# A change to a kernel

A Trainium2 kernel in raw Bass. Each change is traced through the code before it is run; then its result is given, and at the end why.

## The inputs

From the reference program:

~~~python
D_MODEL = 1024
BATCH = 1
SEQ = 512
DEPTH = 2
PLE_DIM = 256
HEAD_DIM = 64
SB_WIDTH = D_MODEL // 4
SB_HEADS = SB_WIDTH // HEAD_DIM
MLA_WIDTH = D_MODEL // 2
MLA_HEADS = MLA_WIDTH // HEAD_DIM
MLA_NOPE_DIM = 64
MLA_ROPE_DIM = 32
MLA_V_DIM = HEAD_DIM
MLA_Q_RANK = 384
MLA_KV_RANK = 256
CONV_WIDTH = D_MODEL // 4
CONV_K = 3
MIX_WIDTH = SB_WIDTH + MLA_WIDTH + CONV_WIDTH
IN_SIZES = (SB_WIDTH, SB_WIDTH, SB_WIDTH,
            MLA_Q_RANK, MLA_KV_RANK, MLA_ROPE_DIM,
            CONV_WIDTH, CONV_WIDTH, CONV_WIDTH)
IN_WIDTH = sum(IN_SIZES)
D_FF = 2816
Q_BLOCK = 128
ROPE_BASE = 10000.0
EPS = 1e-6
NEG_INF = -1e30
N_HEADS_A = 12
N_KV_A = 4
IDX_HEADS = 8
IDX_DIM = 64
IDX_ROPE_DIM = 32
TOPK_MAX = 256
DIL_PATTERNS = ((128, 1), (512, 4), (2048, 16))
HEADS_PER_DIL = 4
N_MEM_HEADS = 4
MEM_TOKENS = 256
D_FF_2 = ((8 * D_MODEL // 3 + 255) // 256) * 256
BLK = 128
ROPE_THETA = 10000.0
NEG = -1e30
A_IN = sum(A_SIZES)
B_IN = sum(B_SIZES)
def setup_inputs(seed=0):
    out = dict(first_inputs(seed))
    for name, value in second_inputs(seed + 1).items():
        if name != "x":
            out[name + "_2"] = value
    return out
def setup_inputs(seed=0):
    import zlib
    import numpy as np
    out = dict(_drawn_inputs(seed))
    spreads = {}
    factors = {'g_mla_q': 6.565,
     'g_mla_kv': 4.512,
     'g_ple_pre': 3.488,
     'l0_norm_mix_2': 7.922,
     'l0_norm_mem_2': 8.0,
     'l0_norm_ffn_2': 7.766,
     'l1_norm_mix_2': 8.0,
     'l1_norm_mem_2': 22.373,
     'l1_norm_ffn_2': 21.551}
    for name, (base, spread) in spreads.items():
        noise = np.random.default_rng([zlib.crc32(name.encode()), seed]).standard_normal(out[name].shape)
        drawn = base * np.exp(spread * noise) if base else spread * noise
        out[name] = __import__('jax').numpy.asarray(drawn.astype(out[name].dtype))
    for name, factor in factors.items():
        out[name] = (out[name] * factor).astype(out[name].dtype)
    return out
~~~

## The kernel

This version passes the check below. Parts that the changes do not touch are left out, as marked.

~~~python
from contextlib import ExitStack, contextmanager
import numpy as np
import concourse.bass as bass
from concourse import mybir
P = 128
D, S, DEPTH = 1024, 512, 2
KD = D // P
QB = S // P
PLE = 256
HD = 64
FF = 2816
KF = FF // P
QR, KVR = 384, 256
KQ, KKV = QR // P, KVR // P
MH, NOPE, ROPE = 8, 64, 32
MQ = NOPE + ROPE
# ... lines 17 to 25 left out
TILES = 8
DOWN = (8, 8, KF - 16)
UP_PIECES, DOWN_PIECES = 2 * KF, 3 * KD
FFN_PIECES = UP_PIECES + DOWN_PIECES
IN_A, IN_DSA, IN_DIL = 18, 18, 20
LAYER_PIECES = 2 * FFN_PIECES + IN_A + MH + KD + 2 + KD
PIECES = DEPTH * LAYER_PIECES + (IN_DSA + 4 + KD + FFN_PIECES) + (IN_DIL + 4 + KD // 2 + FFN_PIECES)
# ... lines 33 to 37 left out
NW = W_INV + 3
C_ID, C_TRI, C_ONEN, C_PMLA, C_PFULL, C_PIDX = range(0, 6 * P, P)
NC_F = 6 * P
M_CAUSAL, M_STRICT, M_DIL16, M_BAND = 0, P, 2 * P, 3 * P
# ... lines 42 to 47 stand in the diff
PI_C = float(TWO_PI - PI_A - PI_B)
ROUND = 12582912.0
class Counts:
    def __init__(self, engine, credit, trips):
# ... lines 52 to 59 left out
    def full(self, s, k=1):
        self.items[s.name] = self.items.get(s.name, 0) + k
        return self._value(s) + self.credit.get(s.name, 0)
    def room(self, s, k=1):
        self.items[s.name] = self.items.get(s.name, 0) + k
        return self._value(s)
    def now(self, s):
        return self._value(s) + self.credit.get(s.name, 0)
    @contextmanager
    def loop(self, n):
        self.calls += 1
        key = (str(self.e.engine), self.calls)
        self.e.nop(nofuse=True)
        with self.e.Fori(0, n) as i:
            before = dict(self.items)
            self.loops.append((i, self.trips.get(key, {})))
            yield i
            self.loops.pop()
        per = {s: v - before.get(s, 0) for s, v in self.items.items()}
        self.trips[key] = per
        for s, v in per.items():
            self.items[s] = before.get(s, 0) + n * v
def program(nc, A, trips):
# ... lines 83 to 89 left out
    def sb(name, shape, dt=F32, offset=None):
        n = int(np.prod(shape[1:])) * (2 if dt == BF16 else 4)
        o = region(-(-n // 32) * 32) if offset is None else offset
        return nc.alloc_sbuf_tensor_at(name, list(shape), dt, offset=o)
    KB = 1024
    X = sb("X", [P, KD, S])
    HH = sb("HH", [P, KD, S], F32R)
    HL = sb("HL", [P, KD, S], F32R)
    raw = sb("raw", [P, 2, TILES * P])
    WH = sb("WH", [P, 2, TILES * P], F32R)
    WL = sb("WL", [P, 2, TILES * P], F32R)
# ... lines 101 to 106 stand in the diff
    TL = sb("TL", [P, S], offset=TLo)
    Yo = region(16 * KB)
    Y = sb("Y", [P, KD, S], offset=Yo)
    GS, US = Y[:, 0:2], Y[:, 2:4]
    cf = sb("cf", [P, NC_F])
    mb = sb("mb", [P, NM], BF16)
    identb = sb("identb", [P, P], BF16)
    VALL = sb("VALL", [P, DEPTH * NV + NW])
    VL = sb("VL", [P, NV])
    tabM = sb("tabM", [P, 2, S])
# ... lines 117 to 123 stand in the diff
    HIDH = sb("HIDH", [P, KF, S], F32R, offset=ar)
    HIDL = sb("HIDL", [P, KF, S], F32R, offset=ar + KF * 2 * KB)
    PROJ = sb("PROJ", [P, 20, S], offset=ar)
    QM = sb("QM", [P, MH, S], offset=ar + 40 * KB)
# ... lines 128 to 136 left out
    VT = sb("VT", [P, 3, QB, 4 * HD], offset=ar + 76 * KB)
    VTM = VT[:, 0:2].rearrange("p a b c -> p (a b c)").rearrange("p (b c) -> p b c", b=QB)
    VMEM = sb("VMEM", [P, MB, 4 * HD], offset=TLo)
    PH = sb("PH", [P, 2, S], F32R, offset=ar + 40 * KB)
    PL = sb("PL", [P, 2, S], F32R, offset=ar + 44 * KB)
    PRAW = sb("PRAW", [P, 2, S], offset=ar + 48 * KB)
    NRAW = sb("NRAW", [P, KD, MEM], offset=Yo)
    PR = sb("PR", [P, 2, 2 * S], offset=Yo)
    PRT = sb("PRT", [P, 2, 2 * S], offset=Yo + 8 * KB)
    SBE = sb("SBE", [P, 2, S], offset=Yo)
    SBL = sb("SBL", [P, 10 * P], offset=Yo + 4 * KB)
    SBW = sb("SBW", [P, 10 * P], offset=Yo + 9 * KB)
    MRAW = sb("MRAW", [P, NM], offset=ar)
    POSI = sb("POSI", [P, 2, S], I32, offset=ar + 20 * KB)
    PA, PB, PC, PD = (ctx.enter_context(nc.psum_tensor(f"ps{x}", [P, 2, S], F32)) for x in "ABCD")
    MS_Y, MS_X = PD[:, 0], PD[:, 1]
    credit = {}
    def sem(name, start=0):
        credit[name] = start
        return ctx.enter_context(nc.semaphore(name))
    landed = [sem("w_landed0"), sem("w_landed1")]
    w_hi = sem("w_hi")
    w_split = sem("w_split", 2)
    piece_used = sem("piece_used", 2)
    consts_in = sem("consts_in")
    consts_ok = sem("consts_ok")
    vec_ok = sem("vec_ok")
    dve_step = sem("dve_step")
    act_step = sem("act_step")
# ... lines 166 to 171 stand in the diff
    gs_ready, sg_ready, hf_ready, hidh_ready, hid_ready = map(sem, ("gs_ready", "sg_ready", "hf_ready", "hidh_ready", "hid_ready"))
    gu_free = sem("gu_free", 2)
    yb_ready = sem("yb_ready")
    pj_done = sem("pj_done", 2)
    vt_ready, vt_done = sem("vt_ready"), sem("vt_done", 2)
    z_ready, zl_ready, zsp_ready, e_ready, w_ready = map(sem, ("z_ready", "zl_ready", "zsp_ready", "e_ready", "w_ready"))
    sbo_ready = sem("sbo_ready")
    cv_ready = sem("cv_ready")
    oh_ready, ol_ready = sem("oh_ready"), sem("ol_ready")
# ... lines 181 to 184 left out
    s_ready, nm_ready, p_exp, p_norm, pt_ready, pv_done = map(sem, ("s_ready", "nm_ready", "p_exp", "p_norm", "pt_ready", "pv_done"))
    pt_done = sem("pt_done", 2)
# ... lines 187 to 190 left out
    p_in, p_ready = sem("p_in"), sem("p_ready")
# ... lines 192 to 194 left out
    ident, tri, onen = cf[:, C_ID:C_ID + P], cf[:, C_TRI:C_TRI + P], cf[:, C_ONEN:C_ONEN + P]
    W_AT = DEPTH * NV
    w_col = lambda c: VALL[:, W_AT + c:W_AT + c + 1]
    v_col = lambda c: VL[:, c:c + 1]
# ... lines 199 to 215 left out
    def dil_rows():
        for h in range(4):
            r, c = slice(64 * (h % 2), 64 * (h % 2) + 64), h // 2
            for b in range(QB):
# ... lines 220 to 222 left out
                segs = [(q[0], k[0], band, 0, 0, S), (q[1], k[1], mb[:, M_CAUSAL:M_CAUSAL + P], S, S, P),
# ... lines 224 to 227 left out
    def mem_rows(first_q):
        for h in range(4):
            r = slice(64 * (h % 2), 64 * (h % 2) + 64)
            for b in range(QB):
                yield h, PROJ[r, first_q + h // 2, b * P:(b + 1) * P], \
                    [(KVM[r, h // 2, :], None, 0, 0, MEM)], \
                    [VMEM[:, j, h * HD:(h + 1) * HD] for j in range(MB)], slice(b * P, (b + 1) * P)
# ... lines 235 to 242 stand in the diff
        return [(g, min(4, len(values) - g)) for g in range(0, len(values), 4)]
    def rope_list(which):
        if which == "mla":
            return [(PROJ[:, 17], P, tabM, C_PMLA)] + [(QM[:, h], MQ, tabM, C_PMLA) for h in range(MH)]
        if which == "dsa":
            return [(PROJ[:, c], P, tabI, C_PIDX) for c in range(10, 15)] + \
# ... lines 249 to 269 left out
    def _(sp):
# ... lines 271 to 275 left out
        for k in range(KD):
            sp.wait_ge(yb_ready, DEPTH * KD + k + 1)
            sp.dma_start(A["out"][k], Y[:, k]).then_inc(out_done, 16)
        sp.wait_ge(out_done, 16 * KD)
    @block.gpsimd
    def _(pool):
        n = Counts(pool, credit, trips)
# ... lines 283 to 321 stand in the diff
                    output_room(normed)
                    for q, tiles in enumerate(DOWN):
                        pe.wait_ge(w_split, n.full(w_split))
                        piece((3 * j + q) % 2, PC[:, j], HIDH[:, 8 * q:], HIDL[:, 8 * q:], tiles, q == 0, q == 2)
            if normed:
                mean_square_y()
        def output_room(normed):
            if normed:
                pe.wait_ge(ysq_ready, n.room(ysq_ready))
            else:
                pe.wait_ge(x_ready, n.full(x_ready) - 2)
# ... lines 333 to 355 stand in the diff
            pe.wait_ge(pt_done, n.now(pt_done))
            for v, (src, dst) in enumerate(v_list(which)):
                pe.wait_ge(vt_done, n.room(vt_done))
                bank = PC[:, v % 2]
                for b, s in enumerate(src):
                    t = pe.transpose(bank[:, b * P:(b + 1) * P], s, ident)
                t.then_inc(vt_ready, 1)
        def stick_breaking():
# ... lines 364 to 370 left out
            def r(u):
                h, b = SB_UNITS[u]
                pe.wait_ge(zsp_ready, n.full(zsp_ready))
                for k in range(b, QB):
                    o = sb_bank(b)[:, (k - b) * P:]
                    mm = pe.matmul(o, tri if k == b else onen, SBL[:, sb_at(k):sb_at(k) + sb_w(k)], start=False,
                                   stop=k == QB - 1, skip_group_check=True)
                mm.then_inc(e_ready, 1)
            def pv(h):
                pe.wait_ge(w_ready, w_base + QB * (h + 1))
                for b in range(QB):
                    o = PD[64 * (h % 2):64 * (h % 2) + 64, h // 2, b * P:S]
                    mm = pe.matmul(o, VT[:, 0, b, h * HD:(h + 1) * HD], SBW[:, sb_at(b):sb_at(b) + sb_w(b)],
# ... lines 384 to 406 left out
        def turn(which):
            pe.wait_ge(vt_done, n.now(vt_done))
            pe.wait_ge(pt_done, n.now(pt_done))
            for v, (src, rows, tab, perm) in enumerate(rope_list(which)):
                pe.wait_ge(rot_done, n.room(rot_done))
                j = v % 2
                pe.matmul(PC[0:rows, j], cf[0:rows, perm:perm + rows], src[0:rows], start=True, stop=True).then_inc(rot_ready, 1)
        def attend(which):
            rows = RAN[which]()
            pe.wait_ge(rot_done, n.now(rot_done))
            pe.wait_ge(vt_done, n.now(vt_done))
            pe.wait_ge(ol_ready, n.now(ol_ready))
            exp_base, out_base = n.now(p_exp), n.now(ol_ready)
# ... lines 420 to 459 stand in the diff
            pe.wait_ge(ol_ready, n.now(ol_ready))
            pe.wait_ge(pt_done, n.now(pt_done))
            with n.loop(KD // 2):
                for j in range(2):
                    output_room(normed)
                    pe.wait_ge(w_split, n.full(w_split))
# ... lines 466 to 468 left out
        def memory_heads():
            squares(KD, MEM, out=PB[:, 0])
            pe.wait_ge(ch_ready, n.full(ch_ready, KD))
            pe.wait_ge(cl_ready, n.full(cl_ready, KD))
            for c in range(4):
                pe.wait_ge(pj_done, n.room(pj_done))
                pe.wait_ge(w_split, n.full(w_split))
# ... lines 476 to 485 stand in the diff
            n.full(ol_ready, 4)
            mla_heads()
            pe.wait_ge(mla_done, n.now(mla_done))
            turn("mla")
            to_tokens("mla")
# ... lines 491 to 509 stand in the diff
            turn(kind)
            to_tokens(kind)
            if kind == "dsa":
                pe.wait_ge(vt_done, n.room(vt_done))
# ... lines 514 to 530 left out
            else:
                pe.wait_ge(ol_ready, n.now(ol_ready))
                pe.wait_ge(pt_done, n.now(pt_done))
                with n.loop(KD // 4):
                    for j in range(4):
                        output_room(False)
# ... lines 537 to 545 stand in the diff
        def load(dst, src, s):
            act.dma_start(dst, src).then_inc(s, 16)
        act.sem_inc(ysq_ready, 2)
        act.sem_inc(vt_done, 2)
        load(X[:], A["x"], consts_in)
        load(VALL[:], A["vec"], consts_in)
        load(cf[:], A["cf"], consts_in)
        load(MRAW[:], A["mask"], consts_in)
        load(POSI[:, 0], A["pos"], consts_in)
        load(POSI[:, 1], A["pos2"], consts_in)
        def rstd(src, out, size, ready, extra=0.0, w=S):
            act.activation(TL[:, 0:w], src[:, 0:w], ACT.Ln, scale=-1.0 / size, bias=epsc[:, 0:1]).then_inc(act_step, 1)
            act.wait_ge(act_step, n.full(act_step))
            act.activation(out[:, 0:w], TL[:, 0:w], ACT.Exp, scale=-0.5, bias=0.0 if not extra else lnsc[:, 0:1]).then_inc(ready, 1)
        def pre_norm(gain, first=False):
            for k in range(KD):
                if not first:
# ... lines 563 to 571 stand in the diff
            if layer is not None:
                act.nop(nofuse=True)
                load(PRAW[:], A["p"][bass.ds(layer, 1)].rearrange("a p c n -> p (a c) n"), p_in)
            rstd(MS_Y, RY, D, ry_ready)
            pre_norm(gain)
        def squares(chunks, bank, size, out, extra=0.0, w=S):
            for k, c in enumerate(chunks):
                act.wait_ge(sq_used, n.room(sq_used))
                act.activation(SQ[:, k % 2, 0:w], c, ACT.Square).then_inc(sq_ready, 1)
# ... lines 581 to 586 stand in the diff
                    act.activation(GS[:, j], GS[:, j], ACT.Silu).then_inc(sg_ready, 1)
# ... lines 588 to 593 stand in the diff
                return
            with n.loop(KD // 2) as i:
                for j in range(2):
                    output(i, j, PC[:, j], 3)
        def output(i, j, src, pieces):
            act.wait_ge(piece_used, n.full(piece_used, pieces))
# ... lines 600 to 603 left out
        def to_tokens(which):
            for v, (src, dst) in enumerate(v_list(which)):
                act.wait_ge(vt_ready, n.full(vt_ready))
                bank = PC[:, v % 2, 0:len(src) * P].rearrange("p (b c) -> p b c", c=P)
                act.activation(dst, bank, ACT.Copy).then_inc(vt_done, 1)
        def stick_breaking():
# ... lines 610 to 628 left out
                    weight(u - 1)
            act.wait_ge(sbo_ready, n.full(sbo_ready))
            for c in range(2):
                act.activation(HH[:, c], PD[:, c], ACT.Copy).then_inc(oh_ready, 1)
# ... lines 633 to 657 stand in the diff
                act.wait_ge(tab_arg, n.full(tab_arg))
# ... lines 659 to 664 stand in the diff
            ffn()
            residual(lambda k: v_col(V_PRE_MIX + k))
            n.full(piece_used, IN_A)
            act.wait_ge(pj_done, n.full(pj_done, IN_A))
# ... lines 669 to 680 left out
            with n.loop(KD // 2) as i:
                for j in range(2):
                    output(i, j, PC[:, j], 1)
            residual(lambda k: v_col(V_PRE2 + k))
            ffn()
            residual(lambda k: v_col(V_PRE_PLE + k), layer)
            act.wait_ge(p_in, n.full(p_in, 16))
# ... lines 688 to 693 stand in the diff
                    act.activation(T[:, j], T[:, j], ACT.Sigmoid).then_inc(sg_ready, 1)
                    act.wait_ge(yb_ready, n.full(yb_ready))
# ... lines 696 to 701 stand in the diff
            n.full(piece_used, pieces + 4)
            act.wait_ge(pj_done, n.full(pj_done, pieces))
            load(NRAW[:], A["mem"], mem_in)
# ... lines 705 to 710 stand in the diff
                act.activation(NH[:, k], NRAW[:, k], ACT.Copy, scale=w_col((W_MEM0 if kind == "dsa" else W_MEM1) + k)).then_inc(ch_ready, 1)
            n.full(pj_done, 4)
            to_tokens("mem")
            to_tokens(kind)
            if kind == "dsa":
# ... lines 716 to 730 left out
    def _(dve):
# ... lines 732 to 736 left out
        def step(ins):
            ins.then_inc(dve_step, 1)
            dve.wait_ge(dve_step, n.full(dve_step))
        def low_part(k, gain):
            dve.wait_ge(hh_ready, n.full(hh_ready))
            dve.scalar_tensor_tensor(out=HL[:, k], in0=X[:, k], scalar=gain(k), in1=HH[:, k],
                                     op0=ALU.mult, op1=ALU.subtract).then_inc(hl_ready, 1)
# ... lines 744 to 756 stand in the diff
                    if per[j]:
                        dve.wait_ge(piece_used, n.full(piece_used, per[j]))
                    else:
# ... lines 760 to 765 stand in the diff
        def clear_sum():
            step(dve.memset(YSS[:], 0.0))
        def add_squares(j):
            dve.wait_ge(ysq_ready, n.full(ysq_ready))
            dve.tensor_tensor(YSS[:], YSS[:], SQ[:, j], ALU.add).then_inc(yss_step, 1)
            dve.wait_ge(yss_step, n.full(yss_step))
        def ffn(normed=True):
            dve.wait_ge(rs_ready, n.full(rs_ready))
            with n.loop(KF // 2) as i:
                for j in range(2):
                    dve.wait_ge(piece_used, n.full(piece_used))
                    dve.tensor_tensor(GS[:, j], PA[:, j], RS[:], ALU.mult).then_inc(gs_ready, 1)
                    dve.wait_ge(piece_used, n.full(piece_used))
                    dve.tensor_tensor(US[:, j], PB[:, j], RS[:], ALU.mult).then_inc(gu_free, 1)
                    dve.wait_ge(gu_free, n.full(gu_free))
                    dve.wait_ge(sg_ready, n.full(sg_ready))
                    dve.tensor_tensor(US[:, j], US[:, j], GS[:, j], ALU.mult).then_inc(hf_ready, 1)
                    dve.wait_ge(hidh_ready, n.full(hidh_ready))
                    m = bass.ds(2 * i + j, 1)
                    dve.tensor_tensor(HIDL[:, m].rearrange("p a n -> p (a n)"), US[:, j],
                                      HIDH[:, m].rearrange("p a n -> p (a n)"), ALU.subtract).then_inc(hid_ready, 1)
            if normed:
                n.full(piece_used, DOWN_PIECES)
                outputs()
        def outputs():
            clear_sum()
            with n.loop(KD // 2):
# ... lines 793 to 803 stand in the diff
                dve.wait_ge(zl_ready, n.full(zl_ready))
                if u >= QB and u % QB == 0:
                    dve.wait_ge(e_ready, e_base + u)
                dve.scalar_tensor_tensor(out=SBL[:, sb_at(b):sb_at(b) + sb_w(b)], in0=sb_bank(b), scalar=0.0,
                                         in1=SBE[:, u % 2, 0:sb_w(b)], op0=ALU.max, op1=ALU.add).then_inc(zsp_ready, 1)
# ... lines 809 to 814 left out
        def low_of(src, c):
            dve.wait_ge(oh_ready, n.full(oh_ready))
            dve.tensor_tensor(HL[:, c], src, HH[:, c], ALU.subtract).then_inc(ol_ready, 1)
# ... lines 818 to 853 left out
        def share_key():
            dve.wait_ge(rot_done, n.now(rot_done))
            dve.wait_ge(mla_done, n.now(mla_done))
            for h in range(MH):
                ins = dve.tensor_copy(PROJ[NOPE:MQ, h], PROJ[NOPE:MQ, 17])
# ... lines 859 to 878 stand in the diff
                w = (b + 1) * P
                dve.wait_ge(lr_ready, n.full(lr_ready))
                if h == 0:
                    ins = dve.tensor_scalar(score[b][:], T[:, i % 2, 0:w], WIT[:, b, h:h + 1], None, ALU.mult)
                else:
                    ins = dve.scalar_tensor_tensor(out=score[b][:], in0=T[:, i % 2, 0:w], scalar=WIT[:, b, h:h + 1],
# ... lines 885 to 913 left out
        for ins in (dve.memset(epsc[:], EPS), dve.memset(lnsc[:], float(np.log(MQ ** -0.5))),
                    dve.tensor_copy(mb[:], MRAW[:]), dve.tensor_copy(identb[:], ident),
                    dve.tensor_copy(POS2[:], POSI[:, 1]), dve.tensor_copy(RY[:], POSI[:, 0])):
# ... lines 917 to 924 left out
        with n.loop(DEPTH) as layer:
# ... lines 926 to 947 left out
            dve.tensor_tensor(PL[:], PRAW[:], PH[:], ALU.subtract).then_inc(p_ready, 1)
            n.full(p_ready)
            for m in range(KD):
                done = piece_used if m % 4 == 3 else part_done
                dve.wait_ge(done, n.full(done))
                dve.tensor_copy(PROJ[:, m], PA[:, m % 2]).then_inc(pj_done, 1)
# ... lines 954 to 968 stand in the diff
            s = HD ** -0.5
            for first, count, scale in (((0, 6, s), (6, 10, 1.0), (16, 2, s)) if kind == "dsa" else
                                        ((0, 2, s), (2, 4, 1.0), (6, 2, s), (8, 4, 1.0), (12, 2, s), (14, 4, 1.0), (18, 2, s))):
                evacuate(first, count, scale)
# ... lines 973 to 977 left out
                dve.scalar_tensor_tensor(out=NL[:, k], in0=NRAW[:, k], scalar=w_col((W_MEM0 if kind == "dsa" else W_MEM1) + k),
                                         in1=NH[:, k], op0=ALU.mult, op1=ALU.subtract).then_inc(cl_ready, 1)
# ... lines 980 to 996 left out
def constants():
# ... lines 998 to 1011 left out
    q, key = k[:, None], k[None, :]
# ... lines 1013 to 1019 left out
def tiles(w, m, width=P):
    return w[:, m * P:m * P + width].reshape(-1, P, width).transpose(1, 0, 2)
def weight_stream(a):
# ... lines 1023 to 1031 left out
    def ffn(gate, up, down):
        for m in range(KF):
            put(tiles(gate, m))
            put(tiles(up, m))
        for m in range(KD):
            t = tiles(down, m)
            for q in range(3):
                put(t[:, 8 * q:8 * q + DOWN[q]])
# ... lines 1040 to 1066 left out
    cols = np.concatenate([np.arange(h * HD, (h + 1) * HD) for h in order])
# ... lines 1068 to 1095 left out
def vectors(a, inv):
    cols = lambda g: np.asarray(g).reshape(-1, P).T
# ... lines 1098 to 1129 left out
~~~

## The check

Each version is built for the chip and then run in the instruction-level simulator with its race detector on. The run must end, and the outputs must be finite and agree with the reference within bounds. A version can fail by a data race, a semaphore race, a deadlock, NaN or inf, wrong values, a read of memory that it has not written, or a refusal by the build. The simulator fills memory that was never written with NaN and refuses most reads of bytes that still belong to an earlier tile.

## Change 1, to the kernel above

~~~diff
--- before.py
+++ after.py
@@ -42,6 +42,7 @@
 NM = 3 * P + QB * S
 F32, F32R, BF16, I32 = mybir.dt.float32, mybir.dt.float32r, mybir.dt.bfloat16, mybir.dt.int32
 ALU, ACT, AX = mybir.AluOpType, mybir.ActivationFunctionType, mybir.AxisListType
+LOG_EXP = "natural_log_exp_and_others"
 TWO_PI = 2.0 * np.pi
 PI_A = float(np.float32(6.28125))
 PI_B = float(int((TWO_PI - PI_A) * 2 ** 20) / 2 ** 20)
@@ -101,6 +102,7 @@
     RS = sb("RS", [P, S])
     RY = sb("RY", [P, S])
     YSS = sb("YSS", [P, S])
+    XSS = YSS
     SQ = sb("SQ", [P, 2, S])
     T = sb("T", [P, 2, S])
     TLo = region(2 * KB)
@@ -117,7 +119,7 @@
     POS2 = sb("POS2", [P, S])
     zero = sb("zero", [P, 1])
     epsc, lnsc = sb("epsc", [P, 1]), sb("lnsc", [P, 1])
-    stat = sb("stat", [P, 2, 4])
+    stat = sb("stat", [P, 4, 4])
     top8 = sb("top8", [P, QB, 8])
     WIT = sb("WIT", [P, QB, IDXH])
     ar = region(88 * KB)
@@ -166,6 +168,8 @@
     x_ready = sem("x_ready")
     hh_ready, hl_ready = sem("hh_ready"), sem("hl_ready")
     sq_ready, sq_used = sem("sq_ready"), sem("sq_used", 2)
+    xs_ready, xs_used = sem("xs_ready"), sem("xs_used", 2)
+    xms_ready = sem("xms_ready")
     rs_ready, ry_ready = sem("rs_ready"), sem("ry_ready")
     ysq_ready, yss_step = sem("ysq_ready", 2), sem("yss_step", 2)
     ms_ready = sem("ms_ready")
@@ -235,8 +239,16 @@
     RAN = {"mla": lambda: list(mla_rows()), "dsa": lambda: list(dsa_rows()), "dil": lambda: list(dil_rows()),
            "mem_dsa": lambda: list(mem_rows(16)), "mem_dil": lambda: list(mem_rows(18))}
     O_AT = {"mla": 2, "dsa": 0, "dil": 0, "mem_dsa": 6, "mem_dil": 2}
-    def score_bank(n):
-        return (PA, PB)[n % 2]
+    def ring(which):
+        return (2, 1) if which == "dil" else (4, 2)
+    def score_bank(i, deep):
+        if deep == 2:
+            return (PA, PB)[i % 2][:, :, :].rearrange("p a n -> p (a n)")
+        return (PA, PB)[i % 4 // 2][:, i % 2]
+    def slot(t, i, deep):
+        flat = t[:, :, :].rearrange("p a n -> p (a n)")
+        w = 4 * S // deep
+        return flat[:, i % deep * w:(i % deep + 1) * w]
     def row_width(row):
         return max(seg[-2] + seg[-1] for seg in row[2])
     def groups(values):
@@ -283,39 +295,99 @@
         pool.sem_inc(w_split, 2)
         pool.memset(zero[:], 0.0).then_inc(w_hi, 1)
         pool.wait_ge(w_hi, n.full(w_hi))
-        with n.loop(PIECES // 2) as i:
-            for j in range(2):
-                pool.wait_ge(landed[j], n.full(landed[j], 16))
-                pool.wait_ge(piece_used, n.room(piece_used))
-                pool.tensor_tensor(WH[:, j], raw[:, j], zero[:, 0:1].broadcast_to([P, TILES * P]), ALU.subtract).then_inc(w_hi, 1)
-                pool.wait_ge(w_hi, n.full(w_hi))
-                pool.tensor_tensor(WL[:, j], raw[:, j], WH[:, j], ALU.subtract).then_inc(w_split, 1)
+        pool.sem_inc(xs_used, 2)
+        def split(j, tiles):
+            w = tiles * P
+            pool.wait_ge(landed[j], n.full(landed[j], 16))
+            pool.wait_ge(piece_used, n.room(piece_used))
+            pool.tensor_tensor(WH[:, j, 0:w], raw[:, j, 0:w], zero[:, 0:1].broadcast_to([P, w]), ALU.subtract).then_inc(w_hi, 1)
+            pool.wait_ge(w_hi, n.full(w_hi))
+            pool.tensor_tensor(WL[:, j, 0:w], raw[:, j, 0:w], WH[:, j, 0:w], ALU.subtract).then_inc(w_split, 1)
+        def split_all(pieces, tiles=TILES):
+            with n.loop(pieces // 2):
+                for j in range(2):
+                    split(j, tiles)
+        def first_two_and_squares(tiles=TILES):
+            split(0, tiles)
+            split(1, tiles)
+            sum_squares()
+        def sum_squares():
+            for k in range(KD):
+                pool.wait_ge(xs_ready, n.full(xs_ready))
+                if k == 0:
+                    ins = pool.tensor_tensor(XSS[:], SQ[:, 0], zero[:, 0:1].broadcast_to([P, S]), ALU.subtract)
+                else:
+                    ins = pool.tensor_tensor(XSS[:], XSS[:], SQ[:, k % 2], ALU.add)
+                ins.then_inc(xs_used, 1)
+                pool.wait_ge(xs_used, n.full(xs_used))
+        def ffn():
+            split_all(UP_PIECES - 2)
+            with n.loop(KD // 2):
+                for q in range(6):
+                    split(q % 2, DOWN[q % 3])
+        first_two_and_squares()
+        with n.loop(DEPTH):
+            ffn()
+            first_two_and_squares()
+            split_all(IN_A - 2)
+            split_all(MH, KQ + KKV)
+            split_all(KD)
+            first_two_and_squares()
+            ffn()
+            first_two_and_squares()
+            split_all(KD)
+            first_two_and_squares()
+        for kind in ("dsa", "dil"):
+            split_all((IN_DSA if kind == "dsa" else IN_DIL) - 2)
+            split_all(4)
+            split_all(KD if kind == "dsa" else KD // 2)
+            first_two_and_squares()
+            ffn()
+            if kind == "dsa":
+                first_two_and_squares()
+            else:
+                sum_squares()
     @block.tensor
     def _(pe):
         n = Counts(pe, credit, trips)
         pe.sem_inc(piece_used, 2)
-        def piece(slot, out, hi, lo, tiles, start=True, stop=True, chunks_ready=None, cols=(0, P), first_tile=0, done=piece_used):
+        def piece(slot, out, hi, lo, tiles, start=True, stop=True, cols=(0, P), first_tile=0, done=piece_used):
             for t in range(tiles):
-                if chunks_ready:
-                    pe.wait_ge(chunks_ready[0], n.full(chunks_ready[0]))
-                    pe.wait_ge(chunks_ready[1], n.full(chunks_ready[1]))
                 w = slice((first_tile + t) * P + cols[0], (first_tile + t) * P + cols[1])
                 pe.matmul(out, WH[:, slot, w], hi[:, t], start=start and t == 0, stop=False)
                 pe.matmul(out, WL[:, slot, w], hi[:, t], start=False, stop=False)
                 mm = pe.matmul(out, WH[:, slot, w], lo[:, t], start=False, stop=stop and t == tiles - 1)
             if done is not None:
                 mm.then_inc(done, 1)
+        def first_pair(out0, out1):
+            pe.wait_ge(w_split, n.full(w_split, 2))
+            for k in range(KD):
+                pe.wait_ge(hh_ready, n.full(hh_ready))
+                pe.wait_ge(hl_ready, n.full(hl_ready))
+                w, a, z = slice(k * P, (k + 1) * P), k == 0, k == KD - 1
+                for slot, out in enumerate((out0, out1)):
+                    pe.matmul(out, WH[:, slot, w], HH[:, k], start=a, stop=False)
+                    pe.matmul(out, WL[:, slot, w], HH[:, k], start=False, stop=False)
+                    mm = pe.matmul(out, WH[:, slot, w], HL[:, k], start=False, stop=z)
+                    if z:
+                        mm.then_inc(piece_used, 1)
+        def mean_square_x():
+            pe.wait_ge(xs_used, n.full(xs_used, KD))
+            pe.matmul(MS_X, onen, XSS[:], start=True, stop=True).then_inc(xms_ready, 1)
         def ffn(normed=True):
-            def up(ready):
+            def gate_or_up(slot, out):
+                pe.wait_ge(w_split, n.full(w_split))
+                piece(slot, out, HH, HL, KD)
+            pe.wait_ge(gu_free, n.room(gu_free, 2))
+            first_pair(PA[:, 0], PB[:, 0])
+            gate_or_up(0, PA[:, 1])
+            mean_square_x()
+            gate_or_up(1, PB[:, 1])
+            with n.loop(KF // 2 - 1):
                 for j in range(2):
                     pe.wait_ge(gu_free, n.room(gu_free))
-                    pe.wait_ge(w_split, n.full(w_split))
-                    piece(0, PA[:, j], HH, HL, KD, chunks_ready=(hh_ready, hl_ready) if ready and j == 0 else None)
-                    pe.wait_ge(w_split, n.full(w_split))
-                    piece(1, PB[:, j], HH, HL, KD)
-            up(True)
-            with n.loop(KF // 2 - 1):
-                up(False)
+                    gate_or_up(0, PA[:, j])
+                    gate_or_up(1, PB[:, j])
             pe.wait_ge(hid_ready, n.full(hid_ready, KF))
             with n.loop(KD // 2):
                 for j in range(2):
@@ -333,23 +405,24 @@
         def mean_square_y():
             pe.wait_ge(yss_step, n.full(yss_step, KD))
             pe.matmul(MS_Y, onen, YSS[:], start=True, stop=True).then_inc(ms_ready, 1)
-        def stream_squares():
-            n.full(x_ready, KD)
-            squares(KD)
         def squares(k, width=S, out=MS_X):
             for i in range(k):
                 pe.wait_ge(sq_ready, n.full(sq_ready))
                 pe.matmul(out[:, 0:width], onen, SQ[:, i % 2, 0:width],
                           start=i == 0, stop=i == k - 1).then_inc(sq_used, 1)
         def project(pieces, rest=0):
-            def pair(ready):
-                for j in range(2):
-                    pe.wait_ge(pj_done, n.room(pj_done))
+            def pair(reused):
+                for j in range(2):
+                    if reused:
+                        pe.wait_ge(pj_done, n.room(pj_done))
                     pe.wait_ge(w_split, n.full(w_split))
-                    piece(j, PA[:, j], HH, HL, KD, chunks_ready=(hh_ready, hl_ready) if ready and j == 0 else None)
-            pair(True)
-            with n.loop(pieces // 2 - 1):
-                pair(False)
+                    piece(j, PA[:, j], HH, HL, KD)
+            first_pair(PB[:, 0], PB[:, 1])
+            mean_square_x()
+            n.room(pj_done, 4)
+            pair(False)
+            with n.loop(pieces // 2 - 2):
+                pair(True)
         def to_tokens(which):
             pe.wait_ge(pj_done, n.now(pj_done))
             pe.wait_ge(rot_done, n.now(rot_done))
@@ -420,40 +493,46 @@
             turned = 0
             def scores(i):
                 h, q, segs, values, cols = rows[i]
-                if i >= 2:
-                    pe.wait_ge(p_exp, exp_base + i - 1)
-                bank = score_bank(i)
-                for k, seg in enumerate(segs):
+                if i >= deep:
+                    pe.wait_ge(p_exp, exp_base + i - deep + 1)
+                bank = score_bank(i, deep)
+                for seg in segs:
                     qa, key, mask, at_mask, at_key, w = (q, *seg) if q is not None else seg
-                    mm = pe.matmul(bank[:, at_key // S, at_key % S:at_key % S + w], qa, key, start=at_key % S == 0,
-                                   stop=mask is None, skip_group_check=True)
+                    mm = pe.matmul(bank[:, at_key:at_key + w], qa, key, start=at_key % S == 0, stop=mask is None, skip_group_check=True)
                     if mask is not None:
-                        o = bank[:, at_mask // S, at_mask % S:at_mask % S + mask.shape[-1]]
-                        mm = pe.matmul(o, identb[:], mask, start=False, stop=True, skip_group_check=True)
+                        mm = pe.matmul(bank[:, at_mask:at_mask + mask.shape[-1]], identb[:], mask, start=False, stop=True,
+                                       skip_group_check=True)
                 mm.then_inc(s_ready, 1)
-            def weigh(i):
+            def turn_row(i):
                 nonlocal turned
-                h, q, segs, values, cols = rows[i]
                 pe.wait_ge(p_norm, n.full(p_norm))
-                for g, m in groups(values):
+                for g, m in groups(rows[i][3]):
                     pe.wait_ge(pt_done, n.room(pt_done))
                     for b in range(m):
-                        t = pe.transpose(PC[:, turned % 2, b * P:(b + 1) * P], PR[:, i % 2, (g + b) * P:(g + b + 1) * P], ident)
+                        t = pe.transpose(PC[:, turned % 2, b * P:(b + 1) * P], slot(PR, i, deep)[:, (g + b) * P:(g + b + 1) * P], ident)
                     t.then_inc(pt_ready, 1)
                     turned += 1
+            def weigh(i):
+                nonlocal weighed
+                h, q, segs, values, cols = rows[i]
                 if i % 8 == 0 and i >= 16:
                     pe.wait_ge(ol_ready, out_base + i // 8 - 1)
-                pe.wait_ge(pt_done, n.now(pt_done))
+                weighed += len(groups(values))
+                pe.wait_ge(pt_done, turned_base + weighed)
                 o = PD[64 * (h % 2):64 * (h % 2) + 64, (h // 2) % 2, cols]
                 for b, v in enumerate(values):
-                    mm = pe.matmul(o, v, PRT[:, i % 2, b * P:(b + 1) * P], start=b == 0, stop=b == len(values) - 1,
+                    mm = pe.matmul(o, v, slot(PRT, i, deep)[:, b * P:(b + 1) * P], start=b == 0, stop=b == len(values) - 1,
                                    skip_group_check=True)
                 mm.then_inc(pv_done, 1)
-            for i in range(len(rows) + 1):
+            deep, late = ring(which)
+            weighed, turned_base = 0, n.now(pt_done)
+            for i in range(len(rows) + late + 1):
                 if i < len(rows):
                     scores(i)
-                if i > 0:
-                    weigh(i - 1)
+                if 0 <= i - late < len(rows):
+                    turn_row(i - late)
+                if i - late - 1 >= 0:
+                    weigh(i - late - 1)
             n.full(p_exp, len(rows))
             n.full(ol_ready, len(rows) // 8)
         def out_projection(normed=True):
@@ -476,10 +555,9 @@
                 piece(c % 2, PA[:, c % 2, 0:MEM], NH, NL, KD)
             to_tokens("mem")
         pe.wait_ge(consts_ok, 1)
-        squares(KD)
         with n.loop(DEPTH):
             ffn()
-            stream_squares()
+            n.full(x_ready, KD)
             project(IN_A)
             to_tokens("sb")
             stick_breaking()
@@ -491,19 +569,20 @@
             pe.wait_ge(key_shared, n.full(key_shared))
             attend("mla")
             out_projection()
-            stream_squares()
             ffn()
-            stream_squares()
+            n.full(x_ready, 2 * KD)
             pe.wait_ge(p_ready, n.full(p_ready, 2))
+            pe.wait_ge(pj_done, n.now(pj_done))
             for m in range(KD):
                 pe.wait_ge(pj_done, n.room(pj_done))
                 if m % 4 == 0:
                     pe.wait_ge(w_split, n.full(w_split))
                 piece(m // 4, PA[:, m % 2], PH, PL, 2, first_tile=2 * (m % 4), done=piece_used if m % 4 == 3 else part_done)
+            pe.wait_ge(pj_done, n.now(pj_done))
             project(KD)
             n.room(ysq_ready, KD)
             mean_square_y()
-            stream_squares()
+            n.full(x_ready, KD)
         for kind in ("dsa", "dil"):
             project(IN_DSA if kind == "dsa" else IN_DIL)
             memory_heads()
@@ -537,9 +616,8 @@
                         if j % 2 == 0:
                             pe.wait_ge(w_split, n.full(w_split))
                         piece(j // 2, PC[:, j % 2], HH, HL, 4, first_tile=4 * (j % 2), done=piece_used if j % 2 else part_done)
-            squares(KD)
             ffn(False)
-            squares(KD)
+        mean_square_x()
     @block.scalar
     def _(act):
         n = Counts(act, credit, trips)
@@ -563,9 +641,9 @@
                     act.wait_ge(x_ready, n.full(x_ready))
                 if gain is not None:
                     act.activation(HH[:, k], X[:, k], ACT.Copy, scale=gain(k)).then_inc(hh_ready, 1)
-                act.wait_ge(sq_used, n.room(sq_used))
-                act.activation(SQ[:, k % 2], X[:, k], ACT.Square).then_inc(sq_ready, 1)
-            act.wait_ge(sq_used, n.now(sq_used))
+                act.wait_ge(xs_used, n.room(xs_used))
+                act.activation(SQ[:, k % 2], X[:, k], ACT.Square).then_inc(xs_ready, 1)
+            act.wait_ge(xms_ready, n.full(xms_ready))
             rstd(MS_X, RS, D, rs_ready)
         def residual(gain, layer=None):
             act.wait_ge(ms_ready, n.full(ms_ready))
@@ -581,6 +659,7 @@
             act.wait_ge(sq_used, n.now(sq_used))
             rstd(bank, out, size, rc_ready, extra, w)
         def ffn(normed=True):
+            act.preload_act_table(ACT.Silu)
             with n.loop(KF // 2) as i:
                 for j in range(2):
                     act.wait_ge(gs_ready, n.full(gs_ready))
@@ -588,6 +667,7 @@
                     act.wait_ge(hf_ready, n.full(hf_ready))
                     act.nop(nofuse=True)
                     act.activation(HIDH[:, bass.ds(2 * i + j, 1)].rearrange("p a n -> p (a n)"), US[:, j], ACT.Copy).then_inc(hidh_ready, 1)
+            act.preload_act_table_set(LOG_EXP)
             n.full(piece_used, UP_PIECES)
             if not normed:
                 n.full(piece_used, DOWN_PIECES)
@@ -633,25 +713,25 @@
         def attend(which):
             rows = RAN[which]()
             used_base, turned = n.now(pv_done), 0
-            for i in range(len(rows) + 1):
+            deep, late = ring(which)
+            for i in range(len(rows) + late + 1):
                 if i < len(rows):
                     w = row_width(rows[i])
                     act.wait_ge(nm_ready, n.full(nm_ready))
-                    src = score_bank(i)[:, :].rearrange("p a n -> p (a n)")[:, 0:w]
-                    act.activation(PR[:, i % 2, 0:w], src, ACT.Exp, bias=stat[:, i % 2, 0:1],
-                                   accum_out=stat[:, i % 2, 1:2]).then_inc(p_exp, 1)
-                if i > 0:
-                    k = i - 1
-                    h, values = rows[k][0], rows[k][3]
-                    if k >= 2:
-                        act.wait_ge(pv_done, used_base + k - 1)
-                    for g, m in groups(values):
+                    act.activation(slot(PR, i, deep)[:, 0:w], score_bank(i, deep)[:, 0:w], ACT.Exp, bias=stat[:, i % deep, 0:1],
+                                   accum_out=stat[:, i % deep, 1:2]).then_inc(p_exp, 1)
+                k = i - late
+                if 0 <= k < len(rows):
+                    if k >= deep:
+                        act.wait_ge(pv_done, used_base + k - deep + 1)
+                    for g, m in groups(rows[k][3]):
                         act.wait_ge(pt_ready, n.full(pt_ready))
-                        act.activation(PRT[:, k % 2, g * P:(g + m) * P], PC[:, turned % 2, 0:m * P], ACT.Copy).then_inc(pt_done, 1)
+                        act.activation(slot(PRT, k, deep)[:, g * P:(g + m) * P], PC[:, turned % 2, 0:m * P], ACT.Copy).then_inc(pt_done, 1)
                         turned += 1
-                    if i % 8 == 0:
-                        act.wait_ge(pv_done, used_base + i)
-                        act.activation(HH[:, O_AT[which] + h // 2], PD[:, (h // 2) % 2], ACT.Copy).then_inc(oh_ready, 1)
+                if k > 0 and k % 8 == 0:
+                    h = rows[k - 1][0]
+                    act.wait_ge(pv_done, used_base + k)
+                    act.activation(HH[:, O_AT[which] + h // 2], PD[:, (h // 2) % 2], ACT.Copy).then_inc(oh_ready, 1)
             n.full(pv_done, len(rows))
         def table(tab):
             for t in range(2):
@@ -659,6 +739,7 @@
                 act.activation(tab[:, t], tab[:, t], ACT.Sin).then_inc(tab_ok, 1)
         act.wait_ge(consts_ok, 1)
         table(tabM)
+        act.preload_act_table_set(LOG_EXP)
         pre_norm(lambda k: w_col(W_FIRST + k), first=True)
         with n.loop(DEPTH) as layer:
             act.wait_ge(vec_ok, n.full(vec_ok))
@@ -688,6 +769,7 @@
             act.activation(PH[:], PRAW[:], ACT.Copy).then_inc(p_ready, 1)
             n.full(piece_used, 2 + KD)
             n.full(pj_done, KD)
+            act.preload_act_table(ACT.Sigmoid)
             with n.loop(KD // 2) as i:
                 for j in range(2):
                     act.wait_ge(pj_done, n.full(pj_done))
@@ -696,6 +778,7 @@
                     act.wait_ge(yss_step, n.room(yss_step))
                     act.nop(nofuse=True)
                     act.activation(SQ[:, j], Y[:, bass.ds(2 * i + j, 1)].rearrange("p a n -> p (a n)"), ACT.Square).then_inc(ysq_ready, 1)
+            act.preload_act_table_set(LOG_EXP)
             residual(lambda k: v_col(V_NEXT + k))
         for kind in ("dsa", "dil"):
             pieces = IN_DSA if kind == "dsa" else IN_DIL
@@ -705,6 +788,7 @@
             table(tabF)
             if kind == "dsa":
                 table(tabI)
+            act.preload_act_table_set(LOG_EXP)
             act.wait_ge(mem_in, n.full(mem_in, 16))
             squares([NRAW[:, k] for k in range(KD)], PB[:, 0], D, YSS, w=MEM)
             for k in range(KD):
@@ -744,13 +828,19 @@
             n.full(hl_ready)
         def residual(post, gain):
             dve.wait_ge(ry_ready, n.full(ry_ready))
-            for k in range(KD + 1):
+            for k in range(KD + 2):
                 if k < KD:
-                    step(dve.scalar_tensor_tensor(out=T[:, k % 2], in0=Y[:, k], scalar=v_col(post + k), in1=RY[:],
-                                                  op0=ALU.mult, op1=ALU.mult))
-                    dve.tensor_tensor(X[:, k], X[:, k], T[:, k % 2], ALU.add).then_inc(x_ready, 1)
-                if k > 0:
-                    low_part(k - 1, gain)
+                    if k >= 2:
+                        dve.wait_ge(x_ready, n.now(x_ready))
+                    dve.scalar_tensor_tensor(out=T[:, k % 2], in0=Y[:, k], scalar=v_col(post + k), in1=RY[:],
+                                             op0=ALU.mult, op1=ALU.mult).then_inc(dve_step, 1)
+                    n.full(dve_step)
+                if 1 <= k <= KD:
+                    dve.wait_ge(dve_step, n.now(dve_step) - (1 if k < KD else 0))
+                    dve.tensor_tensor(X[:, k - 1], X[:, k - 1], T[:, (k - 1) % 2], ALU.add).then_inc(x_ready, 1)
+                    n.full(x_ready)
+                if k > 1:
+                    low_part(k - 2, gain)
         def plain_residual(per, gain):
             with n.loop(KD // 2) as i:
                 for j in range(2):
@@ -760,6 +850,7 @@
                         dve.wait_ge(part_done, n.full(part_done))
                     x = X[:, bass.ds(2 * i + j, 1)].rearrange("p a n -> p (a n)")
                     dve.tensor_tensor(x, x, PC[:, j], ALU.add).then_inc(x_ready, 1)
+                    n.full(x_ready)
             if gain is not None:
                 for k in range(KD):
                     low_part(k, gain)
@@ -793,11 +884,17 @@
                 for j in range(2):
                     add_squares(j)
         def evacuate(first, count, scale=1.0):
-            with n.loop(count // 2) as i:
-                for j in range(2):
-                    dve.wait_ge(piece_used, n.full(piece_used))
-                    dve.scalar_tensor_tensor(out=PROJ[:, bass.ds(2 * i + (first + j), 1)].rearrange("p a n -> p (a n)"), in0=PA[:, j],
-                                             scalar=scale, in1=RS[:], op0=ALU.mult, op1=ALU.mult).then_inc(pj_done, 1)
+            def chunk(j, out, src):
+                dve.wait_ge(piece_used, n.full(piece_used))
+                dve.scalar_tensor_tensor(out=out, in0=src, scalar=scale, in1=RS[:], op0=ALU.mult, op1=ALU.mult).then_inc(pj_done, 1)
+            if first == 0:
+                for j in range(2):
+                    chunk(j, PROJ[:, j], PB[:, j])
+                first, count = 2, count - 2
+            if count:
+                with n.loop(count // 2) as i:
+                    for j in range(2):
+                        chunk(j, PROJ[:, bass.ds(2 * i + (first + j), 1)].rearrange("p a n -> p (a n)"), PA[:, j])
         def stick_breaking():
             def softplus(u):
                 h, b = SB_UNITS[u]
@@ -859,20 +956,20 @@
             ins.then_inc(key_shared, 1)
         def attend(which):
             rows = RAN[which]()
-            for i in range(len(rows) + 1):
+            deep, late = ring(which)
+            for i in range(len(rows) + late + 1):
                 if i < len(rows):
                     dve.wait_ge(s_ready, n.full(s_ready))
-                    src = score_bank(i)[:, :].rearrange("p a n -> p (a n)")[:, 0:row_width(rows[i])]
-                    dve.tensor_reduce(stat[:, i % 2, 0:1], src, AX.X, ALU.max, negate=True).then_inc(nm_ready, 1)
-                if i > 0:
-                    k = i - 1
-                    w = row_width(rows[k])
+                    dve.tensor_reduce(stat[:, i % deep, 0:1], score_bank(i, deep)[:, 0:row_width(rows[i])], AX.X, ALU.max,
+                                      negate=True).then_inc(nm_ready, 1)
+                if 1 <= i <= len(rows):
+                    p, st = slot(PR, i - 1, deep)[:, 0:row_width(rows[i - 1])], stat[:, (i - 1) % deep]
                     dve.wait_ge(p_exp, n.full(p_exp))
-                    step(dve.reciprocal(stat[:, k % 2, 2:3], stat[:, k % 2, 1:2]))
-                    dve.tensor_scalar(PR[:, k % 2, 0:w], PR[:, k % 2, 0:w], stat[:, k % 2, 2:3], None, ALU.mult).then_inc(p_norm, 1)
-                    if i % 8 == 0:
-                        h = rows[k][0]
-                        low_of(PD[:, (h // 2) % 2], O_AT[which] + h // 2)
+                    step(dve.reciprocal(st[:, 2:3], st[:, 1:2]))
+                    dve.tensor_scalar(p, p, st[:, 2:3], None, ALU.mult).then_inc(p_norm, 1)
+                if i - late > 0 and (i - late) % 8 == 0:
+                    h = rows[i - late - 1][0]
+                    low_of(PD[:, (h // 2) % 2], O_AT[which] + h // 2)
         def select():
             for i in range((QB - 1) * IDXH):
                 b, h = 1 + i // IDXH, i % IDXH
@@ -954,15 +1051,18 @@
             dve.wait_ge(rs_ready, n.full(rs_ready))
             clear_sum()
             n.full(pj_done, KD)
-            with n.loop(KD // 2) as i:
-                for j in range(2):
-                    m = bass.ds(2 * i + j, 1)
-                    dve.wait_ge(piece_used, n.full(piece_used))
-                    dve.tensor_tensor(T[:, j], PA[:, j], RS[:], ALU.mult).then_inc(pj_done, 1)
-                    dve.wait_ge(sg_ready, n.full(sg_ready))
-                    dve.tensor_tensor(Y[:, m].rearrange("p a n -> p (a n)"), T[:, j], PROJ[:, m].rearrange("p a n -> p (a n)"),
-                                      ALU.mult).then_inc(yb_ready, 1)
-                    add_squares(j)
+            def gated(j, src, y, proj):
+                dve.wait_ge(piece_used, n.full(piece_used))
+                dve.tensor_tensor(T[:, j], src, RS[:], ALU.mult).then_inc(pj_done, 1)
+                dve.wait_ge(sg_ready, n.full(sg_ready))
+                dve.tensor_tensor(y, T[:, j], proj, ALU.mult).then_inc(yb_ready, 1)
+                add_squares(j)
+            for j in range(2):
+                gated(j, PB[:, j], Y[:, j], PROJ[:, j])
+            with n.loop(KD // 2 - 1) as i:
+                for j in range(2):
+                    m = bass.ds(2 * i + (2 + j), 1)
+                    gated(j, PA[:, j], Y[:, m].rearrange("p a n -> p (a n)"), PROJ[:, m].rearrange("p a n -> p (a n)"))
             residual(V_POST_PLE, lambda k: v_col(V_NEXT + k))
         for kind in ("dsa", "dil"):
             dve.wait_ge(rs_ready, n.full(rs_ready))
~~~

### Trace

1. Hunks in order.
   - `LOG_EXP` names an activation table set.
   - `XSS = YSS` is an alias. `stat` grows from [P,2,4] to [P,4,4].
   - New semaphores are `xs_ready`, `xs_used` (start 2) and `xms_ready`.
   - `ring`, `score_bank` and `slot` give 4 slots of 512 columns, or 2 of 1024 for "dil".
   - Pool: one long piece loop becomes phases with `split`, `sum_squares` and narrower widths.
   - PE: `first_pair`, `mean_square_x`, new `ffn`, `project` and `attend`. `stream_squares` and the norms' `squares(KD)` are removed.
   - Act: `pre_norm` waits `xms_ready`; table preloads; `attend` with `late`.
   - DVE: `residual` is pipelined one deeper; `x_ready` is counted; `attend` with `late`; `evacuate` and the gated PLE output read PB first.

2. Pool's piece order. Before the loop 2 pieces are split, then `ffn()` takes UP_PIECES-2 = 42 and 4×6 = 24, totalling 68 = FFN_PIECES. Next come 2+16 = IN_A, 8 = MH, 8 = KD, 2+66 = the second FFN, 2 for PLE, 8 = KD, and 2 of the following stage. That matches LAYER_PIECES. The DOWN widths are 8, 8, 6. MH pieces are split to KQ+KKV = 5 tiles. The `mla_heads` reads are left out; 3+2 tiles is consistent with the names. Nothing contradicts here.

3. Does `XSS = YSS` let Pool overwrite a sum still needed? Act's `residual` first does `act.wait_ge(ms_ready, ...)`, and `ms_ready` is raised by the matmul that reads YSS. Only later do the `xs_ready` increments let Pool write. The next DVE `clear_sum` in PLE follows `rs_ready`, which follows `xms_ready`, raised by the matmul reading XSS. Ordered. The first write at k=0 is a full overwrite from SQ, so no stale bytes enter.

4. SQ handshake. `xs_used` starts at 2 by `pool.sem_inc(xs_used, 2)`. Act waits for 1, 2, 3 and so on. Its third wait needs Pool's first add. Pool waits `n.full(xs_used)` = 3, 4, ..., 10 in the first norm, and PE's `n.full(xs_used, KD)` is 10. All agree, and only Pool increments.

5. First FFN start. PE `first_pair` waits two splits and each chunk's `hh_ready` and `hl_ready`. `gate_or_up(0, PA[:, 1])` needs split 3, which Pool reaches after `sum_squares`. That needs only Act's eight squares, and those depend on X and `xs_used`. `mean_square_x` then follows, and Act gets `xms_ready`. DVE needs `rs_ready` to free the FFN's buffers; PE has not yet waited on `gu_free` beyond the starting 2. No cycle at FFN.

6. `project(IN_A)`: pieces 0 and 1 go to PB, 2 and 3 to PA without a wait, and piece 4 waits `pj_done` ≥ 5. With credit 2 that is three evacuations, so piece 2 has left PA[:,0]. `mean_square_x` is issued before any `pj_done` wait, so Act's `rs_ready` can come. Good.

7. `attend("mla")`: deep 4, late 2. Row 4 reuses PA[:,0] and stat 0 after `p_exp` ≥ base+1, meaning row 0 was exponentiated. Act writes PR slot 0 at row 4. By its iteration 3 it had waited the transposes of row 1, so row 0's reads of PR are finished. PRT slot 0 for row 4 waits `pv_done` ≥ base+1. A PD bank used by rows 16-23 waits `ol_ready` ≥ base+1, the evacuation of rows 0-7. At i=10, k=8: Act waits `pv_done` base+8; PE runs `turn_row(8)` and `weigh(7)` in iteration 10, needing `p_norm` of row 8, which DVE made at i=9. No cycle, and each score row sits in its own bank.

8. DVE `residual`: T[:,0] at k=2 is rewritten after `dve.wait_ge(x_ready, n.now(x_ready))`, covering the add of chunk 0. At k=8 `low_part(6)` has no direct wait on add 6, but it waits `hh_ready`, and Act made HH from X[:,6] after `x_ready`. Ordered.

9. PLE stage, the fourth norm of a layer. Does PE reach `mean_square_x` before anything Act emits afterwards? Act runs `residual(lambda k: v_col(V_PRE_PLE + k), layer)`, ending in `pre_norm`, whose tail is now `act.wait_ge(xms_ready, n.full(xms_ready))`. Only after that come `act.wait_ge(p_in, ...)` and `act.activation(PH[:], PRAW[:], ACT.Copy).then_inc(p_ready, 1)`.

10. The PE side of that stage: `ffn()`, `n.full(x_ready, 2 * KD)`, then `pe.wait_ge(p_ready, n.full(p_ready, 2))`, then eight `piece` calls on PH and PL, then `project(KD)`. `mean_square_x()` for this norm lies inside that `project`, after `first_pair`. The removed `stream_squares()` stood before the `p_ready` wait, and with it went the mean square that fed Act early.

11. Counts for layer 0. `xms_ready` goes to 1 in the first FFN, 2 in `project(IN_A)`, 3 in the second FFN. Act's fourth `pre_norm` waits for 4. The fourth increment needs PE past `p_ready` ≥ 2. `p_ready` starts at 0 (`sem("p_ready")`); one increment is Act's PH copy, the other DVE's `PL = PRAW - PH`, which reads PH. So even the first increment stands behind Act's wait.

12. Could something else raise `xms_ready`? The calls are in `ffn`, `project` and one at the end after both "dsa" and "dil". `ffn(normed=True)` ends with `mean_square_y`, which raises `ms_ready`. None lies between the second FFN and the `p_ready` wait. Act is one in-order stream; the Trainium skill describes ScalarE's queue as strict FIFO, so PH cannot pass ahead of the wait. Pool finishes its eight adds and stops for `piece_used`; DVE stops waiting on PH or `rs_ready`.

13. Remaining places. The gated PLE loop uses PB for 0 and 1, matching `first_pair`. `evacuate(0, 2, s)` skips its loop. `PA`, `PB` and `stat` shapes are legal; growth of `stat` is 32 bytes. Pool touches only SBUF, as it must.

14. Weighing. No race appears in the stages of layer 0 before PLE. The cycle is Act on `xms_ready` ≥ 4, PE on `p_ready` ≥ 2, with `p_ready` behind Act's own wait. It holds on every schedule and stops the run in the first layer. The forecast is a hang.

Verdict before the run: it deadlocks (chance of passing: 3 in 100).

### Result

The version deadlocked.

~~~text
DeadlockException: Deadlock detected!
simulate(): machine quiescent with 8 timeline(s) still parked — deadlock:
  Core 0: PE waits for ACT, ACT waits for PE.
  The program has branches, so an instruction said to be still to come may never run.
  Core 0: PE is stuck at I-3343 (EventSemaphore, just before kernel.py:357): p_ready (Sem162) is 0 and must be >= 2. ACT I-7589 (Activation, kernel.py:769) would add 1, but comes 3 instructions after I-7583, where ACT is stuck; 1 more instruction would add to it.
  Core 0: ACT is stuck at I-7583 (Activation, kernel.py:635): xms_ready (Sem117) is 3 and must be >= 4. PE I-1459 (Matmult, kernel.py:376) adds 1 on each pass of its loop, and PE is stuck in that loop at I-3343; 8 more instructions would add to it.
  Core 0: PL is stuck at I-759 (TensorTensor, kernel.py:303): piece_used (Sem104) is 172 and must be >= 173. PE I-1425 (Matmult, kernel.py:371) adds 1 on each pass of its loop, and PE is stuck in that loop at I-3343; 97 more instructions would add to it.
  Core 0: SP is stuck at I-11775 (FusedRegOps, just before kernel.py:287): w_split (Sem103) is 174 and must be >= 175. PL I-229 (TensorTensor, kernel.py:305) adds 1 on each pass of its loop, and PL is stuck in that loop at I-759; 65 more instructions would add to it.
  Core 0: DVE is stuck at I-9909 (TensorTensor, kernel.py:1045): p_ready (Sem162) is 0 and must be >= 1. ACT I-7589 (Activation, kernel.py:769) would add 1, but comes 3
~~~

## Trying a fix

Steps 9 to 12 found this fault. PE at `p_ready` 0, needing 2, and ACT at `xms_ready` 3, needing 4, are their cycle; PL, SP and DVE follow from it, and the message is cut at DVE. The norm's mean square must be issued before PE waits for `p_ready`, and only once.

~~~diff
--- before.py
+++ after.py
@@ -411,5 +411,5 @@
                 pe.matmul(out[:, 0:width], onen, SQ[:, i % 2, 0:width],
                           start=i == 0, stop=i == k - 1).then_inc(sq_used, 1)
-        def project(pieces, rest=0):
+        def project(pieces, rest=0, summed=False):
             def pair(reused):
                 for j in range(2):
@@ -419,5 +419,6 @@
                     piece(j, PA[:, j], HH, HL, KD)
             first_pair(PB[:, 0], PB[:, 1])
-            mean_square_x()
+            if not summed:
+                mean_square_x()
             n.room(pj_done, 4)
             pair(False)
@@ -572,4 +573,5 @@
             ffn()
             n.full(x_ready, 2 * KD)
+            mean_square_x()
             pe.wait_ge(p_ready, n.full(p_ready, 2))
             pe.wait_ge(pj_done, n.now(pj_done))
@@ -580,5 +582,5 @@
                 piece(m // 4, PA[:, m % 2], PH, PL, 2, first_tile=2 * (m % 4), done=piece_used if m % 4 == 3 else part_done)
             pe.wait_ge(pj_done, n.now(pj_done))
-            project(KD)
+            project(KD, summed=True)
             n.room(ysq_ready, KD)
             mean_square_y()
~~~

Pool splits the two PLE pieces and adds the squares without PE's help, so `xs_used` completes, `xms_ready` reaches 4 and ACT goes on to `PH`. Each layer still raises `xms_ready` four times, and `MS_X` and `XSS` have no other user then. The other norms reach `mean_square_x` without needing later ACT work. The risk is a fault further on that the early hang hid, in attention or in the left-out lines. Chance of passing: 80 in 100.

The patched version passed the check.

The pass bears out the cycle: with `mean_square_x()` ahead of the `p_ready` wait the run ends, on the simulator only, not on a chip. The patch cures it. PE waits for all eight sums before the `PH` and `PL` pieces, but no overlap is given up: ACT's `PH` copy, which those pieces need, already stands behind its wait for `xms_ready`. The cause's "must be issued before PE waits for `p_ready`" is too strong: ACT's `PH` copy could instead move before its `xms_ready` wait.

## Why change 1 failed

The deciding rule, from the code, is that each in-order stream waits for an increment standing behind the other's wait. Before the change, `stream_squares()` ran ahead of the `p_ready` wait and so fed ACT in time. A chip would hang too (not run): the Trainium skill's page on debugging hangs lists unsatisfiable semaphore waits as a cause.

The trace in hindsight. The forecast was right, by the true cause. Steps 9 to 12 decided it, and they hold.

Step 12 left DVE's stop open, "waiting on PH or `rs_ready`"; the message settles it as `p_ready`. Step 2 rested partly on `mla_heads` lines that are left out.

The failing run passed layer 0's MLA attention ring (step 7) but did not reach the rings and Pool counts after layer 0's PLE stage. The patched version ran through them and passed, so no second fault showed behind the first.

To carry over. When work that one engine waits for is moved later in another engine's stream, list every wait the second engine now meets before it, and check that none depends on work the first engine issues after its own wait.
